# A change to a kernel

A Trainium2 kernel in raw Bass. Each change is traced through the code before it is run; then its result is given, and at the end why.

## The inputs

From the reference program:

~~~python
D_MODEL = 1024
BATCH = 1
SEQ = 256
DEPTH = 2
MEM_LEN = 256
HEAD_DIM = 64
POOL_WINDOWS = (2, 4, 8, 16)
POOL_WIDTH = D_MODEL // 4
POOL_GROUP = POOL_WIDTH // len(POOL_WINDOWS)
DSA_HEADS = 8
DSA_WIDTH = DSA_HEADS * HEAD_DIM
DSA_PATTERNS = ((128, 1), (512, 4), (2048, 16))
DSA_BLOCK = 128
MEM_HEADS = 4
MEM_WIDTH = MEM_HEADS * HEAD_DIM
MIX_WIDTH = POOL_WIDTH + DSA_WIDTH + MEM_WIDTH
IN_WIDTH = POOL_WIDTH + 3 * DSA_WIDTH + MEM_WIDTH
SPLITS = (POOL_WIDTH, POOL_WIDTH + DSA_WIDTH, POOL_WIDTH + 2 * DSA_WIDTH, POOL_WIDTH + 3 * DSA_WIDTH)
ROPE_THETA = 500000.0
ROT_DIM = HEAD_DIM // 4
N_EXPERTS = 64
TOP_K = 8
N_GROUPS = 8
TOPK_GROUPS = 4
D_EXPERT = 256
D_SHARED = 256
ROUTED_SCALE = 2.5
MOE_BLOCK = 128
LN_EPS = 1e-5
DEEPNORM_ALPHA = (2 * DEPTH) ** 0.25
DEEPNORM_BETA = (8 * DEPTH) ** -0.25
kernel_name = "hybrid_pool_dilated_mem_moe_deepnorm"
F32 = jnp.float32
_drawn_inputs = setup_inputs
def setup_inputs(seed: int = 0) -> dict:
    key = jax.random.key(seed)
    ks = jax.random.split(key, 20)
    nrm = lambda k, shape, scale: jax.random.normal(k, shape, F32) * scale
    L, D, E = DEPTH, D_MODEL, N_EXPERTS
    return {
        "x": nrm(ks[0], (BATCH, SEQ, D), 1.0),
        "mem": nrm(ks[1], (BATCH, MEM_LEN, D), 1.0),
        "w_in": nrm(ks[2], (L, D, IN_WIDTH), D ** -0.5),
        "w_pool": nrm(ks[3], (L, len(POOL_WINDOWS), POOL_GROUP, POOL_GROUP), POOL_GROUP ** -0.5),
        "pool_scale": 1.0 + nrm(ks[4], (L, POOL_WIDTH), 0.1),
        "w_mem_kv": nrm(ks[5], (L, D, 2 * MEM_WIDTH), D ** -0.5),
        "w_out": nrm(ks[6], (L, MIX_WIDTH, D), MIX_WIDTH ** -0.5 * DEEPNORM_BETA),
        "ln1_g": 1.0 + nrm(ks[7], (L, D), 0.02),
        "ln1_b": nrm(ks[8], (L, D), 0.02),
        "w_router": nrm(ks[9], (L, D, E), D ** -0.5),
        "router_bias": nrm(ks[10], (L, E), 0.01),
        "w_gate": nrm(ks[11], (L, E, D, D_EXPERT), D ** -0.5),
        "w_up": nrm(ks[12], (L, E, D, D_EXPERT), D ** -0.5),
        "w_down": nrm(ks[13], (L, E, D_EXPERT, D), D_EXPERT ** -0.5 * DEEPNORM_BETA),
        "ws_gate": nrm(ks[14], (L, D, D_SHARED), D ** -0.5),
        "ws_up": nrm(ks[15], (L, D, D_SHARED), D ** -0.5),
        "ws_down": nrm(ks[16], (L, D_SHARED, D), D_SHARED ** -0.5 * DEEPNORM_BETA),
        "ln2_g": 1.0 + nrm(ks[17], (L, D), 0.02),
        "ln2_b": nrm(ks[18], (L, D), 0.02),
    }
def setup_inputs(seed=0):
    import zlib
    import numpy as np
    out = dict(_drawn_inputs(seed))
    spreads = {}
    factors = {}
    for name, (base, spread) in spreads.items():
        noise = np.random.default_rng([zlib.crc32(name.encode()), seed]).standard_normal(out[name].shape)
        drawn = base * np.exp(spread * noise) if base else spread * noise
        out[name] = __import__('jax').numpy.asarray(drawn.astype(out[name].dtype))
    for name, factor in factors.items():
        out[name] = (out[name] * factor).astype(out[name].dtype)
    return out
~~~

## The kernel

This version passes the check below. Parts that the changes do not touch are left out, as marked.

~~~python
from contextlib import ExitStack
import numpy as np
import concourse.bass as bass
from concourse import mybir
F32 = mybir.dt.float32
BF16 = mybir.dt.bfloat16
F32R = mybir.dt.float32r
I32 = mybir.dt.int32
ALU = mybir.AluOpType
ACT = mybir.ActivationFunctionType
AX = mybir.AxisListType
P = 128
DEPTH, D, S = 2, 1024, 256
NT = S // P
KD = D // P
# ... lines 16 to 22 left out
E, TOPK, GROUPS, TOP_GROUPS = 64, 8, 8, 4
F = 256
KF = F // P
SLOTS = 32
PAIRS = E // 2
SMALL_W = KD * E + E + 2 * HD + 2
# ... lines 29 to 32 left out
ROUNDS = P // SLOTS
ROUTED_SCALE = 2.5
ALPHA = float((2 * DEPTH) ** 0.25)
EPS = 1e-5
BIG = 1e30
# ... lines 38 to 45 stand in the diff
def constants():
    c = np.zeros((P, NCONST), np.float32)
    def put(name, v):
# ... lines 49 to 57 stand in the diff
    cos, sin = np.ones((P, S)), np.zeros((P, S))
    for h in range(0, P, HD):
        for d in range(ROT):
            cos[h + d] = np.cos(ang[:, d % half])
            sin[h + d] = np.sin(ang[:, d % half]) * (-1 if d < half else 1)
    put("cos", cos)
    put("sin", sin)
    qi, kj = np.arange(S)[:, None], np.arange(S)[None]
    m = np.zeros((S, S))
# ... lines 67 to 69 left out
    m = np.concatenate([m[:P, :P], m[P:]], axis=1)
    put("bias", np.where(m > 0, np.log(np.maximum(m, 1.0)) / SCALE, -BIG))
    s = np.arange(S)
    pool = np.zeros((S, len(WINDOWS), S), np.float32)
    for n, w in enumerate(WINDOWS):
        inside = (qi <= s[None]) & (qi > s[None] - w)
        pool[:, n] = inside / np.minimum(s + 1, w)[None] - (qi == s[None])
    pool = pool.reshape(NT, P, -1).transpose(1, 0, 2).reshape(P, -1)
    bits = np.concatenate([np.where(i < j, 0x3F80, 0), np.full((P, P), 0x3F80)], axis=1).astype(np.uint16)
    return c, bits.view(np.float32), np.ascontiguousarray(pool.astype(np.float32))
# ... lines 80 to 83 left out
def layer_fills(l):
# ... lines 85 to 89 left out
    f += [("raw0", 2), ("raw1", 3), ("raw2", 6), ("raw3", 7), ("v0", 0), ("v1", 1)]
    for c in range(HEAD_PAIRS):
        f += [(f"s{2 * c}", 4), (f"s{2 * c + 1}", 5)]
        f += {0: [("u", 2)], 1: [("qm", 3)], 2: [("pooled", 2)], 3: [("pmix", 3)],
# ... lines 94 to 100 stand in the diff
for _l in range(DEPTH):
    for _name, _b in layer_fills(_l):
        BANK_OF[_name] = _b
        ORDER[_l, _name] = _filled[_b]
        _filled[_b] += 1
CHUNKS = ["kv", "q", "k", "v", "uqm", "wo0", "wo1", "sgu"]
LAST_USE = ["vm", "raw1", "raw3", "v1", "qm", "wo2", "wo3", "sh1"]
# ... lines 108 to 111 left out
def build(nc, x, xt, first, memt, dense, shared_dn, small_w, ln1_g, ln1_b, w_gu, w_dn, ln2_g, ln2_b,
          consts, before_ones, pool_mat, out):
    with ExitStack() as ctx:
        def sb(name, shape, dt=F32):
            return ctx.enter_context(nc.sbuf_tensor(name, shape, dt))
        def sem(name):
            return ctx.enter_context(nc.semaphore(name))
        bank = [ctx.enter_context(nc.psum_tensor(f"bank{i}", [P, 512], F32)) for i in range(8)]
        acc = bank[0:4]
        G, H, Y = bank[4], bank[5], bank[6:8]
        slots = sb("slots", [P, 3, 3 * W_CHUNK])
        xs = sb("xs", [P, NT, D])
# ... lines 124 to 138 left out
        def part(n, dt=F32):
            v = low[:, off[0]:off[0] + n] if off[0] < YS_AT else high[:, off[0] - YS_AT:off[0] - YS_AT + n]
            off[0] += n
            assert off[0] <= YS_AT or off[0] - n >= YS_AT
            assert off[0] <= SCRATCH, off[0]
            return v if dt == F32 else v.bitcast(dt)
# ... lines 145 to 148 left out
        mixT = part(KD * S).rearrange("p (c s) -> p c s", s=S)
        vm = part(2 * S).rearrange("p (t n) -> p t n", t=2)
        uu = part(NT * 256).rearrange("p (t n) -> p t n", t=NT)
        pooledT = uu.rearrange("p t n -> p (t n)").rearrange("p (c s) -> p c s", s=S)
        raw = part(2 * 512).rearrange("p (b n) -> p b n", b=2)
        off[0] -= 2 * 512
        probs = [part(2 * 3 * P).rearrange("p (h n) -> p h n", h=2) for _ in range(2)]
        probs += [qkT[:, 4 * c:4 * c + 4, :].rearrange("p (h c) s -> p h (c s)", h=2) for c in range(2)]
        pT = part(2 * 512).rearrange("p (h n) -> p h n", h=2)
# ... lines 158 to 162 left out
        xsp = part(NT * 3 * D // 2, BF16).rearrange("p (t s d) -> p t s d", t=NT, s=3)
        xres = part(NT * D).rearrange("p (t d) -> p t d", t=NT)
        off[0] -= NT * D
        hT = part(2 * F)
        w3 = part(NT * E * 3 // 2, BF16).rearrange("p (t e s) -> p t e s", t=NT, s=3)
        off[0] += D - 2 * F - NT * E * 3 // 2
        xg_odd = part(KD * 2 * P)
        off[0] += 2 * D + 2 * P
        hh = part(2 * F).rearrange("p (t n) -> p t n", t=NT)
        sg = part(2 * F).rearrange("p (t n) -> p t n", t=NT)
        sel = part(2 * NT * P // 2, BF16).rearrange("p (b t c) -> p b t c", b=2, t=NT)
        pos = part(NT * E)
        off[0] = NT * 3 * D // 2 + D + KD * 2 * P
        sig = part(NT * E)
        biased = part(NT * E)
        masked = part(NT * E)
        chosen = part(NT * E)
        wts = part(NT * E)
        wres = part(NT * E)
# ... lines 182 to 190 stand in the diff
        assert off[0] <= YS_AT + 2 * D
        counts_i = sb("counts_i", [P, 1], I32)
        sdn = sb("sdn", [P, KF * D])
        xg = [v.rearrange("p (k r e s) -> p k r e s", k=KD, r=2, e=2)
# ... lines 195 to 199 left out
        wr = sw[:, 0:KD * E].rearrange("p (k e) -> p k e", k=KD)
        rb = sw[:, KD * E:KD * E + E]
        wp = sw[:, KD * E + E:KD * E + E + 2 * HD].rearrange("p (j d) -> p j d", j=2)
# ... lines 203 to 205 left out
        def cc(name):
            return cst[:, CONSTS[name][0]:CONSTS[name][1]]
        ident = cc("ident")
# ... lines 209 to 214 left out
        mv = small[:, 32:36].rearrange("p (t n) -> p t n", t=NT)
        rstd = small[:, 36:38]
        stats = small[:, 38:62].rearrange("p (t h n) -> p t h n", t=NT, h=2)
# ... lines 218 to 220 left out
        cntf = small[:, 68:69]
        unread = small[:, 69:70]
        varp = small[:, 70:72]
        full = [sem(f"bank{i}_full") for i in range(8)]
        read = [sem(f"bank{i}_read") for i in range(8)]
# ... lines 226 to 240 left out
        var_rd = sem("var_rd")
# ... lines 242 to 244 left out
        chosen_rd = sem("chosen_rd")
        route_rd = sem("route_rd")
        sd_in = sem("sd_in")
        w3_rd = sem("w3_rd")
        split_hi = sem("split_hi")
        split_rs = sem("split_rs")
        split_rd = sem("split_rd")
        ssilu = sem("ssilu")
# ... lines 253 to 256 left out
        class Pass:
            def __init__(self, tag):
                self.sel_rd = sem(f"{tag}_sel_rd")
                self.g_full = sem(f"{tag}_g_full")
# ... lines 261 to 278 left out
        def stand_alone(eng):
            eng.sem_inc(carried, 1)
# ... lines 281 to 286 left out
        def read_at(l, name):
            return read[BANK_OF[name]], ORDER[l, name] + 2
# ... lines 289 to 323 left out
        def _(sp):
# ... lines 325 to 337 left out
            def norms(l, g_, b_):
                sp.dma_start(lng, g_.rearrange("l (o d) -> l o d", o=1)[l].to_broadcast([P, D])).then_inc(ln_in, 16)
                sp.dma_start(lnb, b_.rearrange("l (o d) -> l o d", o=1)[l].to_broadcast([P, D])).then_inc(ln_in, 16)
# ... lines 341 to 357 left out
            for l in range(DEPTH):
# ... lines 359 to 362 left out
                for i in range(4 if l == 0 else 0):
                    a, z = i * 3 * 512, (i + 1) * 3 * 512
                    sp.dma_start(slots[:, 1, a:z], first[:, a:z]).then_inc(first_in[i], 16)
# ... lines 366 to 386 left out
                if l == 0:
                    sp.dma_start(xs[:], x[0].rearrange("(t p) d -> p t d", p=P)).then_inc(x_in, 16)
# ... lines 389 to 401 left out
                sp.wait_ge(*full_at(l, "wo2"))
                load_dn(main, l, 2, 2)
                sp.wait_ge(*full_at(l, "wo3"))
# ... lines 405 to 407 left out
                sp.wait_ge(*full_at(l, "sh1"))
                load_gu(main, l, 2, 2, (1,))
                run(main, l, l, None)
                with sp.If(count_in[sp.engine, l] > SLOTS):
# ... lines 412 to 415 left out
            for t, a, z in ((0, 0, D), (1, 0, D // 2), (1, D // 2, D)):
# ... lines 417 to 420 left out
                sp.dma_start(out[0, t * P:(t + 1) * P, a:z], xs[:, t, a:z]).then_inc(out_done, 16)
            sp.wait_ge(out_done, 16 * 3)
        @block.tensor
        def _(pe):
            def fill(l, name):
                pe.wait_ge(*free_at(l, name))
                return bank[BANK_OF[name]]
            def filled(l, name, ins):
                ins.then_inc(full[BANK_OF[name]], 1)
# ... lines 430 to 443 stand in the diff
                    stand_alone(pe)
                gb = G[:].bitcast(BF16)
                half = sel[:, q // 2 % 2, :, 64 * (q % 2):64 * (q % 2) + 64]
                for t in range(NT):
                    pe.transpose(gb[64 * t:64 * t + 64, 0:P], half[:, t, :], identb[:])
                for t in range(NT):
                    wq = w3[:, t].rearrange("p (r e) s -> p r (e s)", e=2)
                    m = pe.matmul(G[64 * t:64 * t + 64, 256:262], half[:, t, :], wq[:, q, :],
                                  start=True, stop=True)
                m.then_inc(ps.selT_ps, 1)
            def combine(ps, n, b, half):
                pe.wait_ge(ps.lo_rd, 2 * n + half + 1)
                for s in range(2):
                    for t in range(NT):
                        m = pe.matmul(acc[2 * t + half][:, :], selT[64 * t:64 * t + 64, b, :],
                                      ysp[64 * t:64 * t + 64, s, half * 512:(half + 1) * 512],
                                      start=False, stop=False, skip_group_check=True)
                if half:
                    m.then_inc(ps.comb, 1)
            def shared_turn(l, t):
                o = fill(l, f"shT{t}")
                pe.wait_ge(*read_at(l, f"sh{t}"))
                for kc in range(KF):
                    m = pe.transpose(o[:, kc * P:(kc + 1) * P], hh[:, t, kc::KF], ident)
# ... lines 468 to 474 stand in the diff
                o = fill(l, name)
                for kc in range(KF):
                    m = pe.matmul(o[:, :], shared_hT[:, (2 * t + kc) * P:(2 * t + kc + 1) * P],
                                  wd[:, kc, half * 512:(half + 1) * 512],
                                  start=kc == 0, stop=kc == KF - 1, skip_group_check=True)
                filled(l, name, m)
            def run(ps, l, turn, round_):
                base = turn * PAIRS
# ... lines 483 to 493 stand in the diff
                    filling = B + 1 < BLOCKS
                    fills = first_fill + 4 * B + 4 + 2 * j
                    if j == 0:
                        pe.wait_ge(ps.g_sb, first_fill + 4 * B + (4 if B else 2))
                    pe.wait_ge(ps.w_in[0][g], (turn * USES[g] + use) * 16 + 16)
                    if not first:
# ... lines 500 to 510 left out
                    if filling:
                        if j == 0:
                            pe.wait_ge(ps.sel_rd, first_block + B + 2)
                        for i in range(2):
                            if not first:
                                pe.wait_ge(ps.lo_rd, 2 * n - 1 + i)
# ... lines 517 to 522 stand in the diff
                    m.then_inc(ps.hT_ps, 1)
                    if not first:
                        if filling:
                            combine(ps, n - 1, 1 - b, 0)
# ... lines 527 to 529 left out
                    for half in range(2):
                        if filling:
                            pe.wait_ge(ps.g_sb, fills + half + 1)
                        elif not first:
                            pe.wait_ge(ps.lo_rd, 2 * n - 1 + half)
                        for kc in range(KF):
                            for t in range(NT):
                                for a in range(2):
                                    r0 = 64 * t + 32 * a
                                    m = pe.matmul(Y[half][r0:r0 + 32, :], hT[:, kc * P + 64 * a + 32 * t:kc * P + 64 * a + 32 * t + 32],
                                                  DN[g][:, a, kc, half * 512:(half + 1) * 512],
# ... lines 541 to 545 left out
                pairs_of_pass(base, body, 0, (lambda: load_count(pe, l)) if round_ is None else None)
                for half in range(2):
                    combine(ps, base + PAIRS - 1, 1, half)
            within = ExitStack()
            more_rounds(pe, run)
            for l in range(DEPTH):
# ... lines 552 to 587 left out
                else:
# ... lines 589 to 596 left out
                    for g in range(4):
                        pe.wait_ge(*read_at(l, f"xTa{g}"))
# ... lines 599 to 635 left out
                def pool_tokens():
                    pe.wait_ge(*read_at(l, "u"))
# ... lines 638 to 645 left out
                def pool_channels():
                    pe.wait_ge(*read_at(l, "pooled"))
# ... lines 648 to 655 left out
                def project(i, ks):
                    name, t, half = f"wo{i}", i // 2, i % 2
                    w = W[2 if half == 0 else 0]
                    if not any(j == i for j, _ in begun):
                        chunk_wait(l, 5 + half)
                        fill(l, name)
                    o = bank[BANK_OF[name]]
                    for k in ks:
                        pe.wait_ge(*read_at(l, "pmix" if k < 2 else f"o{k - 2}"))
                        first = not any(j == i for j, _ in begun)
                        begun.add((i, k))
                        m = pe.matmul(o[:, :], mixT[:, k, t * P:(t + 1) * P], w[:, k, :],
                                      start=first, stop=k == KD - 1, skip_group_check=True)
                    if k == KD - 1:
                        filled(l, name, m)
# ... lines 671 to 697 left out
                def outputs(c):
                    o = fill(l, f"o{c}")
                    for h in range(2):
                        pe.wait_ge(*read_at(l, f"pT{2 * c + h}"))
# ... lines 702 to 725 left out
                for name in ("v0", "v1"):
                    pe.wait_ge(*read_at(l, name))
# ... lines 728 to 738 left out
                for name in ("qm", "kmT", "vm") + (() if l else ("kmT1", "vm1")):
                    pe.wait_ge(*read_at(l, name))
# ... lines 741 to 743 left out
                project(0, [2, 3, 4, 5])
                project(1, [2, 3, 4, 5])
                turn_probs(4)
                scores(5)
                project(0, [0, 1])
                project(1, [0, 1])
                outputs(4)
                turn_probs(5)
                project(0, [6])
                project(1, [6])
                outputs(5)
                project(2, [0, 1])
# ... lines 756 to 762 stand in the diff
                        name = f"xTb{2 * t + j}"
                        o = fill(l, name)
                        for kk in range(4):
                            m = pe.transpose(o[:, kk * P:(kk + 1) * P], xs[:, t, 4 * j + kk::KD], ident)
                        filled(l, name, m)
                def router(t):
                    for j in range(2):
                        pe.wait_ge(*read_at(l, f"xTb{2 * t + j}"))
                    o = fill(l, f"logit{t}")
                    for k in range(KD):
                        m = pe.matmul(o[:, 0:E], xT[:, k, t * P:(t + 1) * P], wr[:, k, :],
                                      start=k == 0, stop=k == KD - 1)
                    filled(l, f"logit{t}", m)
                def shared_up(t, ks):
                    if ks[0] == 0:
                        fill(l, f"sh{t}")
                    o = bank[BANK_OF[f"sh{t}"]]
                    for k in ks:
                        m = pe.matmul(o[:, :], xT[:, k, t * P:(t + 1) * P], W[1][:, k, :],
                                      start=k == 0, stop=k == KD - 1)
# ... lines 783 to 798 stand in the diff
                for t in range(NT):
                    pe.matmul(o[:, t * E:(t + 1) * E], beforeb, ch[t], start=True, stop=True)
# ... lines 801 to 812 stand in the diff
        def _(act):
            def copy(out_, in_, **kw):
                return act.activation(out_, in_, ACT.Copy, **kw)
            def take(l, name):
                act.wait_ge(*full_at(l, name))
# ... lines 818 to 823 stand in the diff
                def g_quarter(B, quarter, src):
                    act.wait_ge(ps.g_full, first_fill + 4 * B + quarter + 1)
                    dst = xg[B % 2][:, 2 * quarter:2 * quarter + 2].rearrange("p k r e s -> p (k r e s)")
# ... lines 827 to 832 stand in the diff
                    if q // 2 + 1 < BLOCKS:
                        for f in range(2):
                            g_quarter(q // 2 + 1, 2 * (q % 2) + f, Y[f])
                    act.wait_ge(ps.selT_sb, n + 1)
                    for half in range(2):
                        act.wait_ge(ps.y_full, 2 * n + half + 1)
                        copy(ysp[:, 0, half * 512:(half + 1) * 512], Y[half][:, :], scale=wslot[:, b:b + 1])\
                            .then_inc(ps.hi_rd, 1)
                pairs_of_pass(base, body, 0, (lambda: load_count(act, l)) if round_ is None else None)
# ... lines 842 to 845 left out
            for l in range(DEPTH):
# ... lines 847 to 850 left out
                if l == 0:
                    for j in range(2):
                        name = f"kmT{j or ''}"
                        copy(kmT[:, j, :], take(l, name)[:, 0:S]).then_inc(read[BANK_OF[name]], 1)
                    for t in range(2):
                        name = f"vm{t or ''}"
                        copy(vm[:, t, :], take(l, name)[:, 0:256]).then_inc(read[BANK_OF[name]], 1)
# ... lines 858 to 860 left out
                if l:
                    for g in (0, 1, 2):
                        t, j = g // 2, g % 2
                        copy(xT[:, 4 * j:4 * j + 4, t * P:(t + 1) * P],
                             take(l, f"xTa{g}")[:, :].rearrange("p (k s) -> p k s", k=4)).then_inc(read[BANK_OF[f"xTa{g}"]], 1)
# ... lines 866 to 869 left out
                def exps(c):
                    i = c % 2
                    for h in range(2):
# ... lines 873 to 883 left out
                        m.then_inc(*((exp_rd, 1) if c < DSA_PAIRS else (read[BANK_OF[f"s{u}"]], 1)))
                def turned(c):
# ... lines 886 to 888 left out
                    for h in range(2):
                        name = f"pT{2 * c + h}"
                        s_ = take(l, name)
                        copy(pT[:, h, 0:w], s_[:, 0:w]).then_inc(read[BANK_OF[name]], 1)
                def heads_out(c):
                    name = f"o{c}"
                    copy(mixT[:, 2 + c, :], take(l, name)[:, 0:S]).then_inc(read[BANK_OF[name]], 1)
# ... lines 896 to 917 left out
                def split(t, part):
                    if part == 0:
                        act.wait_ge(*x_at(l, 0, t))
                        copy(xsp[:, t, 0, :], xs[:, t, :]).then_inc(split_hi, 1)
                    else:
                        act.wait_ge(split_rs, 2 * l + t + 1)
                        copy(xsp[:, t, 1, :], xres[:, t, :]).then_inc(split_hi, 1)
                def turned_tile(t):
                    for j in range(2):
                        name = f"xTb{2 * t + j}"
                        copy(xT[:, 4 * j:4 * j + 4, t * P:(t + 1) * P],
                             take(l, name)[:, :].rearrange("p (k s) -> p k s", k=4)).then_inc(read[BANK_OF[name]], 1)
                def exp_logits(t):
                    name = f"logit{t}"
                    act.activation(sig[:, t * E:(t + 1) * E], take(l, name)[:, 0:E], ACT.Exp, scale=-1.0)\
                        .then_inc(read[BANK_OF[name]], 1)
# ... lines 934 to 952 stand in the diff
        def _(dve):
            dve.memset(small[:], 0.0)
            dve.memset(power[:], -0.5).then_inc(power_set, 1)
            for s_ in [*read, x_ready]:
                dve.sem_inc(s_, 1)
            dve.wait_ge(const_in, 32)
            dve.tensor_copy(identb[:], ident).then_inc(setup_done, 1)
            links = [0]
            def link(ins):
                links[0] += 1
                ins.then_inc(dve_link, 1)
                dve.wait_ge(dve_link, links[0])
            def take(l, name):
                dve.wait_ge(*full_at(l, name))
# ... lines 967 to 982 stand in the diff
                v = xs[:, t, :]
                link(dve.scalar_tensor_tensor(v, v, mv[:, t, 0:1], lng, ALU.subtract, ALU.mult))
                if l == DEPTH - 1 and i == 1 and t == NT - 1:
                    for h, done in ((0, half_ready), (1, x_ready)):
                        a, z = h * D // 2, (h + 1) * D // 2
                        dve.scalar_tensor_tensor(v[:, a:z], v[:, a:z], rstd[:, t:t + 1], lnb[:, a:z], ALU.mult, ALU.add)\
                            .then_inc(done, 1)
# ... lines 990 to 999 stand in the diff
                    return v[:, t * n:(t + 1) * n]
                chosen_, sig_, wts_, wres_ = map(tile, (chosen, sig, wts, wres))
                link(dve.tensor_tensor_reduce(wts_, chosen_, sig_, 1.0, 0.0, ALU.mult, ALU.add, wsum[:, t:t + 1]))
                link(dve.reciprocal(wrec[:, t:t + 1], wsum[:, t:t + 1]))
                link(dve.tensor_scalar(wts_, wts_, wrec[:, t:t + 1], ROUTED_SCALE, ALU.mult, ALU.mult))
                part3 = [w3[:, t, :, s_] for s_ in range(3)]
                link(dve.tensor_copy(part3[0], wts_))
                link(dve.tensor_tensor(wres_, wts_, part3[0], ALU.subtract))
                link(dve.tensor_copy(part3[1], wres_))
# ... lines 1009 to 1017 stand in the diff
                    dve.tensor_scalar(pos, pos, -float(SLOTS), None, ALU.add).then_inc(ps.pos_rd, 1)
                    dve.wait_ge(ps.pos_rd, round_ + 1)
                slots = cc("slot").unsqueeze(1).to_broadcast([P, 4, SLOTS])
                posv = pos.rearrange("p (t e) -> p t e", t=NT)
                def build_sel(B):
                    for t in range(NT):
                        m = dve.tensor_tensor(sel[:, B % 2, t, :].rearrange("p (e c) -> p e c", e=4), slots,
                                              posv[:, t, 4 * B:4 * B + 4].unsqueeze(2).to_broadcast([P, 4, SLOTS]), ALU.is_equal)
                    m.then_inc(ps.sel_rd, 1)
                def take_selT(n, b):
                    dve.wait_ge(ps.selT_ps, n + 1)
                    dve.tensor_copy(selT[:, b, :], G[:].bitcast(BF16)[:, 0:P])
                    for t in range(NT):
                        for e in range(2):
                            r0 = 64 * t + 32 * e
                            m = dve.tensor_reduce(wslot[r0:r0 + 32, b:b + 1], G[r0:r0 + 32, 256 + 3 * e:259 + 3 * e],
                                                  AX.X, ALU.add)
# ... lines 1035 to 1045 stand in the diff
                    if q % 2 == 0 and q // 2 + 1 < BLOCKS:
                        if not first:
                            dve.wait_ge(ps.selT_ps, n)
                        build_sel(q // 2 + 1)
                    dve.wait_ge(ps.silu_rd, n + 1)
                    dve.tensor_tensor(hh[:, 0, :], sg[:, 0, :], H[:, F:2 * F], ALU.mult).then_inc(ps.h_rd, 1)
                    dve.wait_ge(ps.hT_ps, n + 1)
                    dve.tensor_copy(hT[:, 0:F], H[:, 0:F]).then_inc(ps.hT_sb, 1)
                    dve.wait_ge(ps.selT_sb, n + 1)
                    if not first:
                        dve.wait_ge(ps.lo_rd, 2 * n)
                    for half in range(2):
                        dve.wait_ge(ps.hi_rd, 2 * n + half + 1)
                        dve.scalar_tensor_tensor(ysp[:, 1, half * 512:(half + 1) * 512], Y[half][:, :], wslot[:, b:b + 1],
                                                 ysp[:, 0, half * 512:(half + 1) * 512].bitcast(F32), ALU.mult, ALU.subtract)\
# ... lines 1061 to 1063 left out
                pairs_of_pass(base, body, 0, (lambda: load_count(dve, l)) if round_ is None else None)
                if round_ is not None:
                    dve.wait_ge(ps.comb, base + PAIRS)
            def last_norm(l):
                dve.wait_ge(main.comb, l * PAIRS + PAIRS)
                for t in range(NT):
                    residual_stats(l, 1, t, (f"acc{2 * t}", f"acc{2 * t + 1}"))
# ... lines 1071 to 1074 left out
            for l in range(DEPTH):
                begin(dve, l, within)
                if l:
                    last_norm(l - 1)
                    t, j = 1, 1
                    dve.tensor_copy(xT[:, 4 * j:4 * j + 4, t * P:(t + 1) * P],
                                    take(l, "xTa3")[:, :].rearrange("p (k s) -> p k s", k=4)).then_inc(read[BANK_OF["xTa3"]], 1)
                cos2 = cc("cos").unsqueeze(1).to_broadcast([P, 2, S])
                sin2 = cc("sin").unsqueeze(1).to_broadcast([P, 2, S])
                for i in range(4):
                    dve.wait_ge(*read_at(l, f"raw{i}"))
# ... lines 1086 to 1092 left out
                    dve.tensor_tensor(dst, dst, rt2, ALU.add).then_inc(qk_sb, 1)
                def pool_scaled():
# ... lines 1095 to 1098 left out
                    m.then_inc(read[BANK_OF["pmix"]], 1)
                def maxima(c):
# ... lines 1101 to 1104 left out
                    for h in range(2):
# ... lines 1106 to 1108 left out
                        if c < DSA_PAIRS:
                            for t, a, z in ((0, 0, P), (1, P, 3 * P)):
                                m = dve.tensor_tensor_reduce(prob_of(c)[:, h, a:z], o[:, a:z], cc("bias")[:, a:z], 1.0, -3e38,
                                                             ALU.add, ALU.max, mx_[:, t:t + 1])
                            m.then_inc(read[BANK_OF[f"s{u}"]], 1)
                            dve.wait_ge(*read_at(l, f"s{u}"))
                        else:
                            link(dve.tensor_reduce(mx_, o[:, :].rearrange("p (t s) -> p t s", t=NT), AX.X, ALU.max))
                        dve.tensor_scalar(negm[i][:, 2 * h:2 * h + 2], mx_, -SCALE, None, ALU.mult).then_inc(negm_rd, 1)
                def normalise(c):
                    i = c % 2
                    cuts = ((0, 0, P), (1, P, 3 * P)) if c < DSA_PAIRS else ((0, 0, S), (1, S, 2 * S))
                    for h in range(2):
# ... lines 1122 to 1124 left out
                        else:
                            dve.wait_ge(*read_at(l, f"s{u}"))
                        r_ = rden[i][:, 2 * h:2 * h + 2]
                        link(dve.reciprocal(r_, den[i][:, 2 * h:2 * h + 2]))
                        for t, a, z in cuts:
                            m = dve.tensor_scalar(prob_of(c)[:, h, a:z], prob_of(c)[:, h, a:z], r_[:, t:t + 1], None, ALU.mult)
# ... lines 1131 to 1142 left out
                normalise(4)
                maxima(5)
                normalise(5)
                if l == 0:
# ... lines 1147 to 1158 stand in the diff
                    link(dve.tensor_tensor(biased_, sig_, rb, ALU.add))
                    stand_alone(dve)
                    for j in range(GROUPS):
                        m = dve.max(g8_[:, 8 * j:8 * j + 8], biased_[:, 8 * j:8 * j + 8])
# ... lines 1163 to 1205 stand in the diff
        @block.gpsimd
        def _(pool):
            for l in range(DEPTH):
                for i in range(2):
                    for t in range(NT):
                        n = 4 * l + 2 * i + t + 1
                        pool.wait_ge(var_rd, n)
                        pool.tensor_scalar(varp[:, t:t + 1], mv[:, t, 1:2], EPS, None, ALU.add).then_inc(varp_rd, 1)
                        pool.wait_ge(varp_rd, n)
                        pool.tensor_tensor(rstd[:, t:t + 1], varp[:, t:t + 1], power[:, 0:1], ALU.pow).then_inc(rstd_rd, 1)
def kernel(**inputs):
# ... lines 1217 to 1219 left out
    a = {n: np.asarray(v) for n, v in inputs.items()}
    def by_row(w, parts):
        return w.reshape(DEPTH, P, KD, w.shape[-1])[..., parts].reshape(DEPTH, P, -1)
    w_in, cols = a["w_in"], np.arange(a["w_in"].shape[-1])
# ... lines 1224 to 1226 left out
    chunks += [by_row(w_in, np.concatenate([cols[0:POOL_W], cols[qm0:]]))]
    w_out = a["w_out"].reshape(DEPTH, KD, P, D).transpose(0, 2, 1, 3)
    chunks += [w_out[..., 512 * i:512 * i + 512].reshape(DEPTH, P, -1) for i in range(2)]
    chunks += [by_row(np.concatenate([a["ws_gate"], a["ws_up"]], axis=-1), slice(None))]
    groups = a["w_pool"].reshape(DEPTH, 2, 2, HD, HD).transpose(0, 2, 3, 1, 4).reshape(DEPTH, P, 2 * HD)
    scale = a["pool_scale"].reshape(DEPTH, 2, P).transpose(0, 2, 1)
    bias = np.repeat(a["router_bias"][:, None, :], P, axis=1)
    gate, up = [a[n].reshape(DEPTH * PAIRS, 2, P, KD, F) for n in ("w_gate", "w_up")]
    gate_up = np.stack([gate, up], axis=2).transpose(0, 3, 4, 1, 2, 5).reshape(DEPTH * PAIRS, P, -1)
    down = a["w_down"].reshape(DEPTH * PAIRS, 2, P, KF * D).transpose(0, 2, 1, 3).reshape(DEPTH * PAIRS, P, -1)
    consts, before_ones, pool_mat = constants()
    first = np.concatenate([a["mem"][0].T.reshape(P, 4, 2 * S), chunks[0][0].reshape(P, 4, 2 * 512)], axis=2).reshape(P, -1)
# ... lines 1239 to 1253 left out
~~~

## The check

Each version is built for the chip and then run in the instruction-level simulator with its race detector on. The run must end, and the outputs must be finite and agree with the reference within bounds. A version can fail by a data race, a semaphore race, a deadlock, NaN or inf, wrong values, a read of memory that it has not written, or a refusal by the build. The simulator fills memory that was never written with NaN and refuses most reads of bytes that still belong to an earlier tile. The race detector takes semaphore waits and drains, with what follows from them, as order. Queue order serves between TensorE's matmuls and transposes, except in the row-tile case below; on another engine it does not order a compute instruction's write after an earlier compute instruction's read, whatever the distance. It also counts as data races, when nothing orders them, two engines on one PSUM bank and 32-partition quadrant, reads included; two matmuls from different row tiles of one tiling mode into one bank and quadrant; and two Pool instructions in which different Q7 cores both read or both write the same 16 partitions, the cores being counted from each operand's start partition. A wait on an engine's compute instruction covers its earlier compute instructions. Most reads of SBUF or PSUM bytes last written under another tensor's name are refused, padding included.

## Change 1, to the kernel above

~~~diff
--- before.py
+++ after.py
@@ -38,8 +38,7 @@
 GONE = -3e38
 CONSTS = {}
 _at = 0
-for _n, _w in (("ident", P), ("slot", SLOTS), ("tri", GROUPS * GROUPS),
-               ("cos", S), ("sin", S), ("bias", 3 * P)):
+for _n, _w in (("ident", P), ("slot", SLOTS), ("cos", S), ("sin", S), ("bias", 3 * P)):
     CONSTS[_n] = (_at, _at + _w)
     _at += _w
 NCONST = _at
@@ -49,9 +48,7 @@
         c[:, CONSTS[name][0]:CONSTS[name][1]] = v
     i, j = np.arange(P)[:, None], np.arange(P)[None]
     put("ident", i == j)
-    put("slot", np.arange(SLOTS)[None])
-    g = np.arange(GROUPS)
-    put("tri", (g[None, :] < g[:, None]).reshape(1, -1))
+    put("slot", 1 + np.arange(SLOTS)[None])
     half = ROT // 2
     inv = np.float32(500000.0) ** (-np.arange(0, ROT, 2, dtype=np.float32) / np.float32(ROT))
     ang = np.arange(S, dtype=np.float32)[:, None] * inv[None]
@@ -94,7 +91,7 @@
               4: [("wo0", 2), ("wo1", 3)]}.get(c, [])
         f += [(f"pT{2 * c}", 6), (f"pT{2 * c + 1}", 7), (f"o{c}", c % 2 if c < 4 else 0)]
     f += [("wo2", 1), ("xTb0", 6), ("xTb1", 7), ("wo3", 4), ("logit0", 0), ("sh0", 2), ("xTb2", 6), ("xTb3", 7)]
-    f += [("logit1", 1), ("sh1", 3), ("shT0", 6), ("cum", 0), ("shT1", 7)]
+    f += [("logit1", 1), ("sh1", 3), ("shT0", 6), ("cum", 0), ("shT1", 1)]
     return f + [(f"acc{i}", i) for i in range(4)]
 BANK_OF, ORDER = {}, {}
 _filled = [0] * 8
@@ -182,9 +179,7 @@
         chosenb = part(NT * E // 2, BF16)
         g8 = part(NT * GROUPS * 8)
         gs = part(NT * GROUPS)
-        cmp1 = part(GROUPS * GROUPS)
-        cmp2 = part(GROUPS * GROUPS)
-        rank = part(NT * GROUPS)
+        gtop = part(NT * 8)
         gneg = part(NT * GROUPS)
         top = part(NT * 8)
         shared_hT = part(2 * F)
@@ -430,14 +425,16 @@
             def chunk_wait(l, c, halves=(0, 1)):
                 for h in halves:
                     pe.wait_ge(chunk_in[c % 3][h], chunk_count(l, c))
+            def gather_rows(kk, t, quarter, buf, to):
+                for s in range(3):
+                    m = pe.matmul(to[:].rearrange("p (k x t c) -> p k x t c", k=2, x=4, t=NT)[:, kk, :, t, :],
+                                  xsp[:, t, s, 2 * quarter + kk::KD], sel[:, buf, t, :].rearrange("p (x c) -> p x c", x=4),
+                                  start=s == 0, stop=s == 2)
+                return m
             def gather(ps, quarter, buf, to):
                 for kk in range(2):
-                    k = 2 * quarter + kk
                     for t in range(NT):
-                        for s in range(3):
-                            m = pe.matmul(to[:].rearrange("p (k x t c) -> p k x t c", k=2, x=4, t=NT)[:, kk, :, t, :],
-                                          xsp[:, t, s, k::KD], sel[:, buf, t, :].rearrange("p (x c) -> p x c", x=4),
-                                          start=s == 0, stop=s == 2)
+                        m = gather_rows(kk, t, quarter, buf, to)
                 m.then_inc(ps.g_full, 1)
             def turn_sel(ps, q):
                 if ps is not main:
@@ -468,7 +465,7 @@
                 filled(l, f"shT{t}", m)
             def shared_down(l, t, half):
                 pe.wait_ge(*read_at(l, f"shT{t}"))
-                if t == 0 and half == 1:
+                if t == 0 and half == 0:
                     pe.wait_ge(sd_in, 16 * l + 16)
                 wd = sdn[:].rearrange("p (k n) -> p k n", k=KF)
                 name = f"acc{2 * t + half}"
@@ -483,11 +480,18 @@
                 first_block = turn * BLOCKS
                 first_fill = turn * 4 * BLOCKS
                 pe.wait_ge(ps.sel_rd, first_block + 1)
-                for f in range(4):
-                    gather(ps, f, 0, bank[4 + f])
+                for t in range(NT):
+                    if round_ is None:
+                        pe.wait_ge(split_rd, 2 * l + t + 1)
+                    for f in range(4):
+                        for kk in range(2):
+                            m = gather_rows(kk, t, f, 0, bank[4 + f])
+                        if t == NT - 1:
+                            m.then_inc(ps.g_full, 1)
+                if round_ is None:
+                    shared_turn(l, 1)
+                    pe.wait_ge(w3_rd, l + 1)
                 pe.wait_ge(ps.g_sb, first_fill + 1)
-                if round_ is None:
-                    pe.wait_ge(w3_rd, l + 1)
                 turn_sel(ps, 0)
                 def body(n, q, g, b, use, first, last):
                     B, j = q // 2, q % 2
@@ -517,6 +521,9 @@
                             gather(ps, 2 * j + i, (B + 1) % 2, Y[i])
                     elif not first:
                         combine(ps, n - 1, 1 - b, 0)
+                    if first and round_ is None:
+                        for i in range(4):
+                            shared_down(l, i // 2, i % 2)
                     pe.wait_ge(ps.h_rd, n + 1)
                     for kc in range(KF):
                         m = pe.transpose(H[:, kc * P:(kc + 1) * P], hh[:, 0, kc::KF], ident)
@@ -756,7 +763,7 @@
                 project(0, [7])
                 project(1, [7])
                 project(2, [2, 3, 4, 5, 6, 7])
-                project(3, [0, 1, 2, 3, 4, 5])
+                project(3, [0, 1, 2])
                 def turn_tile(t):
                     pe.wait_ge(*x_at(l, 0, t))
                     for j in range(2):
@@ -783,16 +790,15 @@
                     if ks[-1] == KD - 1:
                         filled(l, f"sh{t}", m)
                 turn_tile(0)
-                project(3, [6, 7])
+                project(3, [3, 4, 5, 6, 7])
                 router(0)
                 chunk_wait(l, 7)
-                shared_up(0, [0, 1, 2, 3, 4, 5])
+                shared_up(0, [0, 1, 2, 3])
                 turn_tile(1)
+                shared_up(0, [4, 5])
+                router(1)
                 shared_up(0, [6, 7])
-                router(1)
-                shared_up(1, [0, 1, 2, 3, 4, 5])
-                shared_turn(l, 0)
-                shared_up(1, [6, 7])
+                shared_up(1, [0, 1, 2, 3])
                 o = fill(l, "cum")
                 pe.wait_ge(chosen_rd, 2 * l + 2)
                 ch = [chosenb[:, t * E:(t + 1) * E] for t in range(NT)]
@@ -801,12 +807,8 @@
                 for t in range(NT):
                     m = pe.matmul(o[:, (NT + t) * E:(NT + t + 1) * E], onesb, ch[t], start=True, stop=True)
                 filled(l, "cum", m)
-                shared_down(l, 0, 1)
-                shared_turn(l, 1)
-                shared_down(l, 0, 0)
-                shared_down(l, 1, 0)
-                shared_down(l, 1, 1)
-                pe.wait_ge(split_rd, 2 * l + 2)
+                shared_up(1, [4, 5, 6, 7])
+                shared_turn(l, 0)
                 run(main, l, l, None)
                 branch(pe, l, within)
         @block.scalar
@@ -818,6 +820,9 @@
                 return bank[BANK_OF[name]]
             def evac(l, name, dst):
                 copy(dst, take(l, name)[:, :]).then_inc(read[BANK_OF[name]], 1)
+            def shared_turned(l, t):
+                copy(shared_hT[:, t * F:(t + 1) * F], take(l, f"shT{t}")[:, 0:F])\
+                    .then_inc(read[BANK_OF[f"shT{t}"]], 1)
             def run(ps, l, turn, round_):
                 base = turn * PAIRS
                 first_fill = turn * 4 * BLOCKS
@@ -827,6 +832,8 @@
                     copy(dst, src[:, :]).then_inc(ps.g_sb, 1)
                 for f in range(4):
                     g_quarter(0, f, bank[4 + f])
+                if round_ is None:
+                    shared_turned(l, 1)
                 def body(n, q, g, b, use, first, last):
                     act.wait_ge(ps.h_full, n + 1)
                     act.activation(sg[:, 0, :], H[:, 0:F], ACT.Silu).then_inc(ps.silu_rd, 1)
@@ -934,19 +941,18 @@
                 def shared_silu(t):
                     act.wait_ge(*full_at(l, f"sh{t}"))
                     act.activation(sg[:, t, :], bank[BANK_OF[f"sh{t}"]][:, 0:F], ACT.Silu).then_inc(ssilu, 1)
+                split(0, 0)
                 turned_tile(0)
-                split(0, 0)
+                split(0, 1)
                 exp_logits(0)
                 turned_tile(1)
                 split(1, 0)
                 exp_logits(1)
+                split(1, 1)
                 prepare(ACT.Silu)
-                split(0, 1)
-                for t in range(NT):
-                    shared_silu(t)
-                    copy(shared_hT[:, t * F:(t + 1) * F], take(l, f"shT{t}")[:, 0:F])\
-                        .then_inc(read[BANK_OF[f"shT{t}"]], 1)
-                split(1, 1)
+                shared_silu(0)
+                shared_turned(l, 0)
+                shared_silu(1)
                 run(main, l, l, None)
                 branch(act, l, within)
         @block.vector
@@ -967,16 +973,22 @@
                 return bank[BANK_OF[name]]
             def evac(l, name, dst):
                 dve.tensor_copy(dst, take(l, name)[:, :]).then_inc(read[BANK_OF[name]], 1)
+            def residual_half(l, i, t, h, name):
+                v = xs[:, t, h * 512:(h + 1) * 512]
+                dve.scalar_tensor_tensor(v, v, ALPHA, take(l, name)[:, :], ALU.mult, ALU.add)\
+                    .then_inc(read[BANK_OF[name]], 1)
+            def half_stats(l, t, h, name):
+                dve.wait_ge(*read_at(l, name))
+                return dve.bn_stats(stats[:, t, h, :], xs[:, t, h * 512:(h + 1) * 512])
+            def all_stats(t, m):
+                link(m)
+                dve.bn_aggr(mv[:, t, :], stats[:, t, :, :]).then_inc(var_rd, 1)
             def residual_stats(l, i, t, names):
                 for h in range(2):
-                    v = xs[:, t, h * 512:(h + 1) * 512]
-                    dve.scalar_tensor_tensor(v, v, ALPHA, take(l, names[h])[:, :], ALU.mult, ALU.add)\
-                        .then_inc(read[BANK_OF[names[h]]], 1)
+                    residual_half(l, i, t, h, names[h])
                 for h in range(2):
-                    dve.wait_ge(*read_at(l, names[h]))
-                    m = dve.bn_stats(stats[:, t, h, :], xs[:, t, h * 512:(h + 1) * 512])
-                link(m)
-                dve.bn_aggr(mv[:, t, :], stats[:, t, :, :]).then_inc(var_rd, 1)
+                    m = half_stats(l, t, h, names[h])
+                all_stats(t, m)
             def normalised(l, i, t):
                 dve.wait_ge(rstd_rd, 4 * l + 2 * i + t + 1)
                 dve.wait_ge(ln_in, 64 * l + 32 * i + 32)
@@ -990,10 +1002,10 @@
                 else:
                     dve.scalar_tensor_tensor(v, v, rstd[:, t:t + 1], lnb, ALU.mult, ALU.add).then_inc(x_ready, 1)
             def split_residual(l, t):
-                dve.wait_ge(split_hi, 4 * l + t + 1)
+                dve.wait_ge(split_hi, 4 * l + 2 * t + 1)
                 dve.tensor_tensor(xres[:, t, :], xs[:, t, :], xsp[:, t, 0, :], ALU.subtract).then_inc(split_rs, 1)
             def split_last(l, t):
-                dve.wait_ge(split_hi, 4 * l + 2 + t + 1)
+                dve.wait_ge(split_hi, 4 * l + 2 * t + 2)
                 dve.tensor_tensor(xsp[:, t, 2, :], xres[:, t, :], xsp[:, t, 1, :], ALU.subtract).then_inc(split_rd, 1)
             def weights(l, t):
                 def tile(v, n=E):
@@ -1009,9 +1021,15 @@
                 m = dve.tensor_tensor(part3[2], wres_, part3[1], ALU.subtract)
                 if t == NT - 1:
                     m.then_inc(w3_rd, 1)
+            def expert_outputs(l, t):
+                dve.wait_ge(ssilu, 2 * l + t + 1)
+                name = f"sh{t}"
+                dve.tensor_tensor(hh[:, t, :], sg[:, t, :], take(l, name)[:, F:2 * F], ALU.mult)\
+                    .then_inc(read[BANK_OF[name]], 1)
             def count_slots(l):
-                dve.wait_ge(*read_at(l, "cum"))
+                link(dve.tensor_reduce(cntf, bank[BANK_OF["cum"]][:, NT * E:2 * NT * E], AX.X, ALU.max))
                 dve.tensor_copy(counts_i[:], cntf).then_inc(route_rd, 1)
+                dve.sem_inc(read[BANK_OF["cum"]], 1)
             def run(ps, l, turn, round_):
                 base = turn * PAIRS
                 if round_ is not None:
@@ -1035,11 +1053,10 @@
                     m.then_inc(ps.selT_sb, 1)
                 build_sel(0)
                 if round_ is None:
-                    split_residual(l, 1)
-                    split_last(l, 0)
                     split_last(l, 1)
                     weights(l, 0)
                     weights(l, 1)
+                    expert_outputs(l, 1)
                     count_slots(l)
                 take_selT(base, 0)
                 def body(n, q, g, b, use, first, last):
@@ -1147,12 +1164,15 @@
                     dve.wait_ge(x_in, 16)
                 residual_stats(l, 0, 0, ("wo0", "wo1"))
                 normalised(l, 0, 0)
+                residual_half(l, 0, 1, 0, "wo2")
+                half_stats(l, 1, 0, "wo2")
                 split_residual(l, 0)
+                split_last(l, 0)
                 def choose(t):
                     def tile(v, n=E):
                         return v[:, t * n:(t + 1) * n]
                     sig_, biased_, masked_, chosen_ = map(tile, (sig, biased, masked, chosen))
-                    g8_, gs_, rank_, gneg_ = tile(g8, GROUPS * 8), tile(gs, GROUPS), tile(rank, GROUPS), tile(gneg, GROUPS)
+                    g8_, gs_, gtop_, gneg_ = tile(g8, GROUPS * 8), tile(gs, GROUPS), tile(gtop, 8), tile(gneg, GROUPS)
                     dve.wait_ge(*read_at(l, f"logit{t}"))
                     link(dve.tensor_scalar(sig_, sig_, 1.0, None, ALU.add))
                     link(dve.reciprocal(sig_, sig_))
@@ -1163,43 +1183,30 @@
                     link(m)
                     g8v = g8_.rearrange("p (j k) -> p j k", k=8)
                     link(dve.tensor_tensor(gs_, g8v[:, :, 0], g8v[:, :, 1], ALU.add))
-                    other = gs_.unsqueeze(1).to_broadcast([P, GROUPS, GROUPS])
-                    own = gs_.unsqueeze(2).to_broadcast([P, GROUPS, GROUPS])
-                    c1 = cmp1.rearrange("p (i j) -> p i j", j=GROUPS)
-                    c2 = cmp2.rearrange("p (i j) -> p i j", j=GROUPS)
-                    dve.tensor_tensor(c1, other, own, ALU.is_gt)
-                    link(dve.tensor_tensor(c2, other, own, ALU.is_equal))
-                    link(dve.tensor_tensor(cmp2, cmp2, cc("tri"), ALU.mult))
-                    link(dve.tensor_tensor(cmp1, cmp1, cmp2, ALU.add))
-                    link(dve.tensor_reduce(rank_, c1, AX.X, ALU.add))
-                    link(dve.tensor_scalar(rank_, rank_, float(TOP_GROUPS), None, ALU.is_lt))
-                    link(dve.tensor_scalar(gneg_, rank_, BIG, -BIG, ALU.mult, ALU.add))
-                    if t == 1:
-                        expert_outputs(0)
+                    stand_alone(dve)
+                    link(dve.max(gtop_, gs_))
+                    link(dve.memset(gtop_[:, TOP_GROUPS:], GONE))
+                    stand_alone(dve)
+                    link(dve.match_replace(gneg_, gtop_, gs_, GONE))
+                    link(dve.tensor_scalar(gneg_, gneg_, GONE / 2, -BIG, ALU.is_ge, ALU.mult))
                     b3 = biased_.rearrange("p (j k) -> p j k", k=8)
                     m3 = masked_.rearrange("p (j k) -> p j k", k=8)
-                    link(dve.tensor_tensor(m3, b3, rank_.unsqueeze(2).to_broadcast([P, GROUPS, 8]), ALU.mult))
-                    link(dve.tensor_tensor(m3, m3, gneg_.unsqueeze(2).to_broadcast([P, GROUPS, 8]), ALU.add))
+                    link(dve.tensor_tensor(m3, b3, gneg_.unsqueeze(2).to_broadcast([P, GROUPS, 8]), ALU.add))
                     stand_alone(dve)
                     link(dve.max(tile(top, 8), masked_))
                     stand_alone(dve)
                     link(dve.match_replace(chosen_, tile(top, 8), masked_, GONE))
+                    dve.tensor_scalar(tile(chosenb), chosen_, GONE / 2, None, ALU.is_lt).then_inc(chosen_rd, 1)
                     link(dve.tensor_scalar(chosen_, chosen_, GONE / 2, None, ALU.is_lt))
-                    dve.tensor_copy(tile(chosenb), chosen_).then_inc(chosen_rd, 1)
-                def expert_outputs(t):
-                    dve.wait_ge(ssilu, 2 * l + t + 1)
-                    name = f"sh{t}"
-                    dve.tensor_tensor(hh[:, t, :], sg[:, t, :], take(l, name)[:, F:2 * F], ALU.mult)\
-                        .then_inc(read[BANK_OF[name]], 1)
-                residual_stats(l, 0, 1, ("wo2", "wo3"))
+                residual_half(l, 0, 1, 1, "wo3")
+                all_stats(1, half_stats(l, 1, 1, "wo3"))
                 normalised(l, 0, 1)
                 choose(0)
+                split_residual(l, 1)
                 choose(1)
-                expert_outputs(1)
+                expert_outputs(l, 0)
                 o = take(l, "cum")
                 link(dve.scalar_tensor_tensor(pos, o[:, 0:NT * E], 1.0, chosen, ALU.add, ALU.mult))
-                dve.tensor_reduce(cntf, o[:, NT * E:2 * NT * E], AX.X, ALU.max).then_inc(read[BANK_OF["cum"]], 1)
-                link(dve.tensor_scalar(pos, pos, -1.0, None, ALU.add))
                 run(main, l, l, None)
                 branch(dve, l, within)
             last_norm(DEPTH - 1)
~~~

### Trace

**1. Hunks in order.**
- Constants: `tri` is dropped and `slot` becomes 1..32.
- `layer_fills`: `shT1` moves from bank 7 to bank 1.
- SBUF parts: `cmp1`, `cmp2` and `rank` (144 words) go and `gtop` (16) comes, so `shared_hT` starts 128 words lower.
- PE helpers: `gather_rows` is split out, and the `sd_in` wait moves to half 0 of t=0.
- PE `run`: gathers go t-outer with `split_rd` waits per t, then `shared_turn(l, 1)`. The four `shared_down` calls move into the first `body`.
- PE layer: `project(3)` is cut at k=3, `shared_up` is re-cut, and the `shared_down` calls before `run` and the `split_rd` wait go.
- ACT: `shared_turned` is added, the splits are reordered, and t=1's turn moves into `run`.
- DVE: residuals and stats are halved, `split_hi` numbers change, `count_slots` takes the reduce, `choose` ranks groups by `max`/`match_replace`, and `chosenb` is written ahead of the in-place `chosen_`.

**2. Slot numbering.** `pos = (cum+1)*chosen` now keeps 1..n, with 0 for unchosen. Slots are 1..32, so 0 matches none. A later round subtracts 32: 33 becomes 1 and 0 becomes -32. The values agree with the old -1 form.

**3. Group choice.** `max(gtop_, gs_)` sorts 8 scores. The memset puts GONE in entries 4..7, and `match_replace` turns the top four in `gs_` to GONE. `is_ge GONE/2` gives 1 for the rest, and times -BIG gives -1e30; kept groups get -0. Adding this to `biased_` masks correctly. Each step is linked: max, memset, replace, scalar. The values close.

**4. `split_hi` and `split_rs` counts, l=0.** ACT order is (0,0), (0,1), (1,0), (1,1), giving 1..4. DVE waits are 1 for `split_residual(0)`, 2 for `split_last(0)`, 3 for `split_residual(1)` and 4 for `split_last(1)`. ACT `split(0,1)` waits `split_rs` 1, and `split(1,1)` waits 2, met after `choose(0)`. `split_rd` reaches 1 and then 2, in t order, as PE waits. For l=1 the bases are 4, 2 and 2. No cycle here.

**5. Tail of `choose`.** The new lines are
`dve.tensor_scalar(tile(chosenb), chosen_, GONE / 2, None, ALU.is_lt).then_inc(chosen_rd, 1)`
`link(dve.tensor_scalar(chosen_, chosen_, GONE / 2, None, ALU.is_lt))`.
The first reads `chosen_` and the second overwrites the same 64 columns. Is there a wait between them on the Vector engine? `chosen_rd` is waited on by PE (`2 * l + 2`), not here. `link` waits after its own instruction, so it orders what follows. The preceding `link(match_replace)` orders only earlier work. The check says queue order on a non-TensorE engine does not order a write after an earlier read. This is an unordered write after read, on both t and both layers. The removed code linked the write first and then read, which was ordered.

**6. Bank 6: `shT0` against the first gather.** `BANK_OF["shT0"]` is 6. PE now ends the layer with `shared_turn(l, 0)`, which transposes into bank 6, and then calls `run`. ACT evacuates it by `shared_turned(l, 0)`, incrementing `read[6]`. In `run`, PE waits for `sel_rd >= first_block + 1` and `split_rd >= 2l+1`, then gathers f=0..3 into `bank[4 + f]`; f=2 is bank 6. Does either wait imply that ACT's copy is done?
- `sel_rd` comes from DVE `build_sel(0)`, which follows `expert_outputs(l, 0)` and `pos`. The latest ACT wait there is `ssilu` 2l+1, and ACT issues `shared_silu(0)` before `shared_turned(l, 0)`.
- `split_rd` comes from `split_last`, whose waits are for `split_hi` up to 4l+4. ACT's `split(1, 1)` also precedes `shared_turned(l, 0)`.
- `expert_outputs(l, 1)` waits `ssilu` 2l+2, which would cover the copy, but it comes after `build_sel(0)` and `split_last(l, 1)`, and PE consumes it only in `shared_turn(l, 1)` after all eight gather groups.

The old code ran `shared_down(l, 0, ...)`, with `pe.wait_ge(*read_at(l, f"shT{t}"))`, before `run`. That wait now sits in the first `body`. So PE writes bank 6 while ACT may still read `shT0`, on the same partitions. The Trainium skill's PSUM page says two engines on one bank and quadrant at once are a collision, with a colliding read mostly returning wrong data; PE does not stall for the reader. The pair is unordered.

**7. Banks 4, 5 and 7.** Bank 4's `wo3` is read by DVE in `residual_half(l, 0, 1, 1, "wo3")`, before `build_sel(0)`, so `sel_rd` covers it. Bank 7's `xTb3` is read by ACT in `turned_tile(1)`, before `split(1, 0)`; `split_residual(l, 1)` waits on that split before `build_sel(0)`, so `sel_rd` covers this too. Bank 5's last occupant is a score bank, consumed before `wo0` fills.

**8. `shT1` in bank 1.** `shared_turn(l, 1)` uses `fill`, which waits for `logit1` to be read. `acc1` then waits for `shT1` through `fill`. PE's turn needs `read_at(sh1)` from `expert_outputs(l, 1)`, which needs `shared_silu(1)`; ACT issues that before its `run`. ACT then does four quarters and `shared_turned(l, 1)`, fed by PE before `body`. No deadlock.

**9. `shared_hT` against `ysp`.** If the parts alias, ACT's first `ysp` write waits `y_full`, and PE issues all `shared_down` matmuls before those. That is ordered. `sd_in` is waited at the first call, (0, 0).

**10. `count_slots`.** The reduce of bank 0 is linked before `dve.sem_inc(read[BANK_OF["cum"]], 1)`, so `acc0` fills after it. `cntf` is written before the copy.

**11. Early split.** ACT's `split(0, 0)` now starts on `x_at` alone, while `project(3)` may still read `mixT`. The offsets that decide any overlap of `mixT` with `xsp` or `xres` are left out, so no verdict rests on it.

**12. Weighing.** Values and counters close. Two unordered pairs remain. The `chosen_` read followed by its in-place overwrite is met first, in `choose(0)` of layer 0. The bank 6 gather over an unread `shT0` follows in the same layer. Neither depends on data, and both are data races, so the forecast is that the race detector refuses this version.

Verdict before the run: it fails with a data race (chance of passing: 4 in 100).

### Result

The version failed with a data race.

~~~text
PsumBankConflict: PSUM bank conflict (core 0): Activation READ(bank6) and the earlier PE WRITE(bank6) both use PSUM bank 6, partitions 0-31, and nothing orders them: the earlier instruction is PE instruction #348 and engine Activation is only synchronized with PE instructions through #330.
Prior Instruction I-8349 :  PE Matmult out=[dt.float32@bank6_set+256:[[512, 128], [64, 4], [1, 32]]] in=[dt.bfloat16@high_set+6656:[[7424, 128], [1, 128]], dt.bfloat16@low_set+2053:[[12288, 128], [8, 128]]] start_tensor_calc=False stop_tensor_calc=True tile_size=(128, 128) tile_position=(0, 0) 
Current Instruction I-15913 : ACT Activation wait:S[bank6_full]>=11 out=[dt.float32@high_set+1024:[[3712, 128], [1, 256]]] in=[dt.float32@bank6_set:[[512, 128], [1, 256]], 0, 1, 0] func=ActivationFunctionType.Copy  update:S[bank6_read]++1
~~~

## Trying a fix

Step 6 found this: PE #348 is the gather into bank 6, the Activation with bank6_full>=11 reads shT0, and PE order reaches only #330. PE must await shT0's read before f=2; banks 4 and 5 need no such wait. Step 5's chosen_ pair, unnamed here, also needs a wait.

~~~diff
--- before.py
+++ after.py
@@ -485,4 +485,6 @@
                         pe.wait_ge(split_rd, 2 * l + t + 1)
                     for f in range(4):
+                        if round_ is None and t == 0 and f == 2:
+                            pe.wait_ge(*read_at(l, "shT0"))
                         for kk in range(2):
                             m = gather_rows(kk, t, f, 0, bank[4 + f])
@@ -1198,4 +1200,5 @@
                     link(dve.match_replace(chosen_, tile(top, 8), masked_, GONE))
                     dve.tensor_scalar(tile(chosenb), chosen_, GONE / 2, None, ALU.is_lt).then_inc(chosen_rd, 1)
+                    dve.wait_ge(chosen_rd, 2 * l + t + 1)
                     link(dve.tensor_scalar(chosen_, chosen_, GONE / 2, None, ALU.is_lt))
                 residual_half(l, 0, 1, 1, "wo3")
~~~

The new PE wait puts the copy of shT0 before every gather into bank 6. ACT reaches that copy without the first g_full, and PE has issued the transposes already, so no cycle arises. The Vector wait counts 1 to 4 over both layers and separates the read of chosen_ from its overwrite. The remaining risk is a later fault that the first one hid, perhaps in left-out lines or in layer 1. Chance of passing: 84 in 100.

The patched version passed the check.

The run confirms the bank 6 wait, though the patched version was not run on a chip. That wait cures the fault. The t=0 gathers into banks 4 and 5 may still overlap the `shT0` copy, and the gathers after them now come after it. The try's "Step 5's chosen_ pair, unnamed here, also needs a wait" is not borne out: the failing run passed both layer 0 `choose` calls without reporting it. That wait adds more order than the runs show to be needed; no run tested it alone.

## Why change 1 failed

The rule, from the check and the PSUM page, is that two engines on one bank and quadrant must be ordered. Before the change, `shared_down(l, 0, ...)` waited for `read_at(l, "shT0")` ahead of `run`. The change moved those calls into the first `body`, after the gathers into bank 6, and no other wait of PE ahead of these gathers covers ACT's copy.

A run on a chip could go wrong if the two overlap: the page says a collision raises an error and mostly gives wrong reads, and the kk=0 matmuls also overwrite the 256 columns being copied.

The trace in hindsight. The forecast was right. Step 6 decided it, naming the exact pair.

Step 12 is not borne out in two places: the `chosen_` overwrite "is met first", and "both are data races". The `sel_rd` wait before the bank 6 gathers puts them after both `choose` calls of layer 0, yet the failing run reported no race on `chosen_`. Step 5 applied the stated write-after-read rule; why the detector accepted the pair is not shown, and a simulator run settles nothing about the chip. The patched version orders the pair, so its pass does not test step 5.

Step 7 is false in "consumed before `wo0` fills": `project(0, [2, 3, 4, 5])` starts `wo0` before `scores(5)`. Bank 5 is likely covered by the `read_at` wait in `normalise(5)` ahead of the residuals.

Step 11 rested on left-out offsets; the run of the patched version shows no fault there.

To carry over. When work that held a wait on a PSUM bank's reader is moved later, check every write that now comes before that wait and reuses the bank, and whether its remaining waits follow from the reader's copy itself rather than from earlier work on that engine.
